# Transformer trunk layer: token mixers, memory cross-attention and convolutional gated feed-forward

A Trainium2 kernel in Tile, and a series of changes to it. Each change is traced through the code, then its result is given.

The kernel keeps activations as `[P, NT]` tiles and splits the operands of its large projections into a high and a low `F32R` part, so that `mm6` accumulates three products in PSUM. Weights come by DMA into `raw` slots, are split by ScalarE and VectorE into `wh`/`wl` pairs and are prefetched by the class `Weights`. The remaining up-projection blocks, from `WARM` to `NF - 1`, use seven combined products per block: `make` builds the weight combinations up to three steps ahead of the product in `rx` tiles, `product` multiplies them by the activation forms in `T`, and `conv` stores the gated result to `fd`. The down-projection reads `fd` back in blocks through `hidden`. Semaphores come from tracked tile accesses, and a tile whose tag has no free slot waits until an earlier tile of that tag has had its last access.

## The inputs

The reference program's inputs, by name, type and shape:

~~~text
x_prompt: float32 [1, 512, 2048]
x_sample: float32 [8, 4, 2048]
cache_mem_k: float32 [1, 8, 256, 512]
cache_mem_v: float32 [1, 8, 256, 512]
state_conv_b: float32 [1, 8, 30, 512]
state_pool: float32 [1, 8, 15, 512]
state_sconv: float32 [1, 8, 2, 512]
state_ffn_conv: float32 [1, 8, 2, 11008]
mem_prompt: float32 [1, 256, 2048]
g_mix_pre: float32 [1, 2048]
g_mix_post: float32 [1, 2048]
g_mem: float32 [1, 2048]
g_x_pre: float32 [1, 2048]
g_x_post: float32 [1, 2048]
g_ffn_pre: float32 [1, 2048]
g_ffn_post: float32 [1, 2048]
w_in: float32 [1, 2048, 4096]
w_out: float32 [1, 2048, 2048]
a_norm_g: float32 [1, 512]
a_ws: float32 [1, 4, 128, 128]
a_bs: float32 [1, 4, 128]
b_conv_w: float32 [1, 31, 512]
b_conv_b: float32 [1, 512]
b_gn_g: float32 [1, 512]
b_gn_b: float32 [1, 512]
c_lin: float32 [1, 4, 128, 128]
c_scale: float32 [1, 512]
d_conv_w: float32 [1, 3, 512]
w_xq: float32 [1, 2048, 512]
w_xk: float32 [1, 2048, 512]
w_xv: float32 [1, 2048, 512]
w_xo: float32 [1, 512, 2048]
w_up: float32 [1, 2048, 11008]
f_conv_w: float32 [1, 3, 11008]
w_down: float32 [1, 5504, 2048]
~~~

## The kernel

This version passes the check below. Parts that the changes do not touch are left out, as marked.

~~~python
from contextlib import ExitStack
import numpy as np
import concourse.bass as bass
import concourse.tile as tile
from concourse import bacc, mybir
from concourse._compat import with_exitstack
from concourse.bass_utils import run_bass_kernel_spmd
F32 = mybir.dt.float32
F32R = mybir.dt.float32r
AF = mybir.ActivationFunctionType
ALU = mybir.AluOpType
AX = mybir.AxisListType
P = 128
NP = 512
NS = 32
NT = NP + NS
HA = 256
DM = 2048
KD = DM // P
NG = 4
W31 = 31
WINS = (2, 4, 8, 16)
DFF = 5504
NF = DFF // P
LAST = ((0, 288), (288, NT))
FB = 8
BLOCKS = (8, 8, 8, 8, 7, 4)
NMEM = 256
EPS = 1e-6
RAW, WHL = 4, 8
NH = NT // 2
WARM = 6
NFORM = 7
QS = 128 ** -0.5
G_MIX_PRE, G_MIX_POST, G_MEM, G_X_PRE, G_X_POST, G_FFN_PRE, G_FFN_POST = range(7)
CV_BW, CV_BB, CV_GG, CV_GB, CV_AG, CV_CS, CV_DW = 0, 124, 128, 132, 136, 140, 144
@with_exitstack
def trunk_kernel(ctx: ExitStack, tc: tile.TileContext, I, O):
    nc = tc.nc
    dma = nc.sync.dma_start
    const = ctx.enter_context(tc.tile_pool(name="const", bufs=1))
    movp = ctx.enter_context(tc.tile_pool(name="movp", bufs=1))
    wp = ctx.enter_context(tc.tile_pool(name="wp", bufs=1))
    psm = ctx.enter_context(tc.tile_pool(name="psm", bufs=3, space=bass.MemoryType.PSUM))
    dram = ctx.enter_context(tc.tile_pool(name="dram", bufs=1, space=bass.MemoryType.DRAM))
    psa = ctx.enter_context(tc.tile_pool(name="psa", bufs=2, space=bass.MemoryType.PSUM))
    ffp = ctx.enter_context(tc.tile_pool(name="ffp", bufs=1))
    trunk = ctx.enter_context(ExitStack())
    resp = [trunk.enter_context(tc.tile_pool(name="resp", bufs=1))]
    def mov(name, dt=F32):
        return movp.tile([P, NT], dt, tag="mov", bufs=32, name=name)
    def res(name, dt=F32):
        return resp[0].tile([P, NT], dt, tag="res", bufs=16, name=name)
    def tmp(name):
        return movp.tile([P, 562], F32, tag="tmp", bufs=7, name=name)
    def mm_ps(name):
        return psm.tile([P, 1024], F32, tag="mm", name=name)
    def aux_ps(name):
        return psa.tile([P, 512], F32, tag="aux", name=name)
    def flat(ps):
        return ps[:, HA:HA + NT]
    def split(hi, lo, src, scale=None):
        if scale is None:
            nc.scalar.activation(hi, src, AF.Copy)
            nc.vector.tensor_tensor(lo, src, hi.bitcast(F32), op=ALU.subtract)
        else:
            nc.scalar.activation(hi, src, AF.Copy, scale=scale)
            nc.vector.scalar_tensor_tensor(lo, src, scale, hi.bitcast(F32), op0=ALU.mult, op1=ALU.subtract)
    def pair_tiles(name):
        return tuple(wp.tile([P, 1024], F32R, tag=f"w{x}", bufs=WHL // 2, name=f"{name}{x}") for x in "hl")
    class Weights:
        def __init__(self, ahead=WHL - 1):
            self.specs, self.held, self.made, self.used, self.ahead = [], {}, 0, 0, ahead
            self.open = None
        def add(self, src, kind="split", n=512, fresh=False):
            self.specs.append((src, kind, n, fresh))
        def pair(self, fresh):
            if self.open is None or fresh:
                self.open = pair_tiles(f"w{self.made}")
                return tuple(t[:, :512] for t in self.open)
            w, self.open = tuple(t[:, 512:] for t in self.open), None
            return w
        def fill(self, upto):
            while self.made < min(upto, len(self.specs)):
                src, kind, n, fresh = self.specs[self.made]
                if kind == "tmp":
                    raw = tmp(f"rawt{self.made}")[:, :512]
                else:
                    raw = wp.tile([P, 512], F32, tag="raw", bufs=RAW, name=f"raw{self.made}")
                dma(raw[:, :n], src)
                w = raw
                if kind == "split":
                    w = self.pair(fresh)
                elif kind == "mov":
                    w = (mov(f"wh{self.made}", F32R), mov(f"wl{self.made}", F32R))
                if kind in ("split", "mov"):
                    split(w[0][:, :n], w[1][:, :n], raw[:, :n])
                self.held[self.made] = w
                self.made += 1
        def next(self):
            self.fill(self.used + 1 + self.ahead)
            self.used += 1
            return self.held.pop(self.used - 1)
    W = Weights()
    C = Weights(RAW - 1)
    background = []
    def pause(cost):
        return cost, lambda: None
    credit = [0.0]
    def spend(budget):
        credit[0] += budget
        while background and credit[0] > 0:
            cost, f = background.pop(0)
            f()
            credit[0] -= cost
        if not background or budget > 1e6:
            credit[0] = 0.0
    HALVES = ((0, HA, 256, 512), (HA, NT, 512, 800))
    def mm6(ps, w, x, start, stop, k=0, halves=HALVES):
        wh, wl = (t[:, k * P:(k + 1) * P] for t in w)
        xh, xl = x
        for q, (a_, b_) in enumerate(((wh, xh), (wh, xl), (wl, xh))):
            for a, b, pa, pb in halves:
                nc.tensor.matmul(ps[:, pa:pb], lhsT=a_, rhs=b_[:, a:b], start=start and q == 0, stop=stop and q == 2)
    def add_project(src, ms, group, order=range(4)):
        for grp in ([ms[:group]] if group > 1 else []) + [[m] for m in (ms[group:] if group > 1 else ms)]:
            for kc in order:
                for m in grp:
                    W.add(src(m, kc))
    def project(ms, getx, evac, group, order=(0, 1, 2, 3), budget=1.2, ahead=0, at_step=None):
        seq = [kc * 4 + kk for kc in order for kk in range(4)]
        at_step = at_step or {}
        for gi, grp in enumerate(([ms[:group]] if group > 1 else []) + [[m] for m in (ms[group:] if group > 1 else ms)]):
# ... lines 134 to 158 left out
    gains = const.tile([P, 7, KD], F32, name="gains")
    dma(gains, I["gains"])
    warm = const.tile([P, 1], F32, name="warm")
    nc.gpsimd.memset(warm, 0.0)
    nc.scalar.activation(warm, warm, AF.Sigmoid)
    ident = const.tile([P, P], F32, name="ident")
    onesd = const.tile([P, P], F32, name="onesd")
    nc.gpsimd.memset(onesd, 1.0 / DM)
    mhalf = const.tile([P, 8], F32, name="mhalf")
    nc.gpsimd.memset(mhalf, -0.5)
    ss = const.tile([P, NT], F32, name="ss")
    rb = const.tile([P, NT], F32, name="rb")
    rb2 = const.tile([P, NT], F32, name="rb2")
    ss2 = rb2
    def gain(which, k):
        return gains[:, which, k:k + 1]
    def rstd_tokens(srcs, name, mean=onesd):
# ... lines 176 to 178 left out
        r = const.tile([P, 5], F32, tag="rt", bufs=3, name=f"r_{name}")
# ... lines 180 to 197 left out
    def rstd(srcs, dst, name, mean=onesd):
        r = []
        return (lambda: r.append(rstd_tokens(srcs, name, mean))), (lambda: broadcast_tokens(r[0], dst, name))
    def add_square(src, dst, first, name, eng=None):
        if first:
            nc.scalar.activation(dst, src, AF.Square)
        else:
            n = src.shape[1]
            sq = tmp(f"sq_{name}")
            nc.scalar.activation(sq[:, :n], src, AF.Square)
            (eng or nc.vector).tensor_tensor(dst, dst, sq[:, :n], op=ALU.add)
    bms = [8, 12, 9, 13, 10, 14, 11, 15]
    dms = [m for i in range(NG) for m in (20 + i, 28 + i, 24 + i)]
    yorder = (3, 0, 2, 1)
    blocks = [list(range(sum(BLOCKS[:i]), sum(BLOCKS[:i + 1]))) for i in range(len(BLOCKS))]
    win, wout, wxk, wxq = (lambda m, kc, n=n: I[n][m, kc] for n in ("w_in", "w_out", "w_xk", "w_xq"))
    wup = lambda m, kc: I["w_up"][m, kc // 2][:, kc % 2 * 512:(kc % 2 + 1) * 512]
    add_project(win, bms, 3)
    add_project(win, [4, 5, 6, 7, *dms, 0, 1, 2, 3, 16, 17, 18, 19], 1)
    add_project(wout, list(range(KD)), 3, yorder)
    add_project(wxk, list(range(NG)), 1)
    for k in range(KD):
        W.add(I["w_xv"][k])
    add_project(wxq, list(range(NG)), 3)
    for j in range(8):
        for a2 in range(2):
# ... lines 224 to 229 left out
    for m in range(KD):
        W.add(I["w_xo"][m])
    warm_up = [m for i in range(WARM) for m in (i, NF + i)]
    add_project(wup, warm_up[:-3], 3)
    add_project(wup, warm_up[-3:], 3)
    def add_down():
        for bi, blk in enumerate(blocks):
            if blk is blocks[-1]:
                for m in range(KD):
                    W.add(I["w_down"][9, m], "split" if m < WHL else "mov", fresh=m == 0)
            else:
                for ms in [range(3)] + [[m] for m in range(3, KD)]:
                    for kc in range(2):
                        for m in ms:
                            if len(blk) == FB or kc == 0:
                                W.add(I["w_down"][bi * 2 + kc, m])
                            else:
                                W.add(I["w_down_3"][m], n=3 * P)
    xs = [None] * KD
    xraw = [None] * KD
    def square_x(k):
        add_square(xraw[k], ss, k == 0, f"x{k}")
    def get_x(k):
        if xs[k] is None:
            xr = xraw[k] = res(f"x{k}")
            dma(xr, I["xT"][k])
            xs[k] = (mov(f"xh{k}", F32R), mov(f"xl{k}", F32R))
            split(*xs[k], xr, gain(G_MIX_PRE, k))
            if k > 3:
                square_x(k)
# ... lines 260 to 264 left out
    with tc.tile_pool(name="ph1", bufs=1) as ph:
        cv = ph.tile([P, 156], F32, name="cv")
        onesm = ph.tile([P, P], F32, name="onesm")
        nc.gpsimd.memset(onesm, 1.0 / P)
        def col(off, i):
            return cv[:, off + i:off + i + 1]
        def smp(t):
            return t[:, NP:NT].rearrange("p (b t) -> p b t", b=8)
        def ext_tile(name, hist, state, i):
            n = NP + hist
            if hist == 30:
                e = ph.tile([P, 814], F32, tag="extb", bufs=4, name=name)
            else:
                e = ph.tile([P, 680], F32, tag="ext", bufs=2, name=name)
# ... lines 279 to 284 left out
        def early_b(m, ps):
            hold[m] = tmp(f"b{m}")[:, :NT]
            nc.scalar.activation(hold[m], flat(ps), AF.Copy)
# ... lines 288 to 303 left out
        def mixer_b(i):
# ... lines 305 to 308 left out
            def tap(t):
                w = col(CV_BW, i * W31 + t)
                if t == W31 - 1:
                    nc.vector.tensor_scalar(acc[:, :NP], e[:, t:t + NP], w, col(CV_BB, i), op0=ALU.mult, op1=ALU.add)
                    nc.vector.tensor_scalar(accs, es[:, :, t:t + 4], w, col(CV_BB, i), op0=ALU.mult, op1=ALU.add)
                else:
                    nc.vector.scalar_tensor_tensor(acc[:, :NP], e[:, t:t + NP], w, acc[:, :NP],
                                                   op0=ALU.mult, op1=ALU.add)
                    nc.vector.scalar_tensor_tensor(accs, es[:, :, t:t + 4], w, accs, op0=ALU.mult, op1=ALU.add)
            def center():
                for a_, b_ in ((0, NP), (NP, NT)):
                    mp = aux_ps(f"bmean{i}_{a_}")
                    nc.tensor.matmul(mp[:, :b_ - a_], lhsT=onesm, rhs=acc[:, a_:b_], start=True, stop=True)
                    nc.vector.tensor_tensor(acc[:, a_:b_], acc[:, a_:b_], mp[:, :b_ - a_], op=ALU.subtract)
                got["sq"] = tmp(f"bsq{i}")[:, :NT]
                nc.scalar.activation(got["sq"], acc, AF.Square)
            def norm():
                got["r"] = rstd_tokens([got["sq"]], f"gn{i}", onesm)
            def norm2():
                broadcast_tokens(got["r"], got["sq"], f"gn{i}")
            def scaled():
                nc.vector.tensor_tensor(acc, acc, got["sq"], op=ALU.mult)
                got["sg"] = tmp(f"bsg{i}")[:, :NT]
                nc.scalar.activation(got["sg"], acc, AF.Sigmoid, scale=col(CV_GG, i), bias=col(CV_GB, i))
                nc.scalar.activation(acc, acc, AF.Identity, scale=col(CV_GG, i), bias=col(CV_GB, i))
            def gate():
                nc.vector.tensor_tensor(acc, acc, got["sg"], op=ALU.mult)
            background.extend([(0.75, lambda t=t: tap(t)) for t in reversed(range(W31))])
            background.extend([(0.5, center), pause(4.0), (0.1, norm), pause(4.0), (0.8, norm2), (0.8, scaled), pause(1.5), (0.8, gate)])
        get_x(0)
        W.fill(3)
        for k in range(1, 4):
            get_x(k)
        W.fill(6)
        dma(cv, I["cv"])
        for k in range(4):
            square_x(k)
        n1, n2 = rstd([ss], rb, "x")
        def n3():
            n2()
            for m in bms[:3]:
                evac_b(m)
        project(bms, get_x, lambda m, ps: early_b(m, ps) if m in bms[:3] else evac_b(m, ps), 3, ahead=4,
                at_step={(1, 3): n1, (1, 5): n3})
        inv = ph.tile([P, 15], F32, name="inv")
        dma(inv, I["inv"])
        clin = ph.tile([P, NG, P], F32, name="clin")
        dma(clin, I["clin"])
        wsT = ph.tile([P, NG, P], F32, name="wsT")
        dma(wsT, I["wsT"])
        bsB = ph.tile([P, NG, P], F32, name="bsB")
        dma(bsB, I["bs"].unsqueeze(0).broadcast_to((P, NG, P)))
        wsS = ph.tile([NS, NG, 8, 4], F32, name="wsS")
        dma(wsS, I["wsS"])
        bsS = ph.tile([P, NG, NS], F32, name="bsS")
        dma(bsS, I["bsS"].unsqueeze(0).broadcast_to((P, NG, NS)))
        gvB = ph.tile([NS, 512], F32, name="gvB")
        dma(gvB, I["agv"].unsqueeze(0).broadcast_to((NS, 512)))
        nc.gpsimd.affine_select(wsT, wsT, pattern=[[0, NG], [1, P]], compare_op=ALU.is_ge, fill=0.0,
                                base=0, channel_multiplier=-1)
        for h in range(NG):
            nc.gpsimd.affine_select(wsS[:, h], wsS[:, h], pattern=[[4, 8], [1, 4]], compare_op=ALU.is_ge, fill=0.0,
                                    base=0, channel_multiplier=-1)
            nc.gpsimd.affine_select(wsS[:, h], wsS[:, h], pattern=[[-4, 8], [0, 4]], compare_op=ALU.is_ge, fill=0.0,
                                    base=0, channel_multiplier=1)
        vt = [None] * NG
        zt = [None] * NG
        def evac_v(m, ps):
            i = m - 4
            vt[i] = res(f"v{i}")
            nc.vector.tensor_tensor(vt[i], flat(ps), rb, op=ALU.mult)
        def gating():
            vn = [None] * 5
            def rows(c):
# ... lines 383 to 386 left out
                st = const.tile([P, 6], F32, tag="bst", bufs=2, name=f"bst{c}")
                mv = const.tile([P, 2], F32, tag="bmv", bufs=2, name=f"bmv{c}")
                r = const.tile([P, 1], F32, tag="brs", bufs=2, name=f"brs{c}")
# ... lines 390 to 393 left out
                vn[c] = ph.tile([n, 512], F32, name=f"vn{c}")
                nc.vector.tensor_scalar(vn[c], tp[:n], mv[:n, 0:1], r[:n], op0=ALU.subtract, op1=ALU.mult)
            def mixed(h):
                zp = aux_ps(f"z{h}")
# ... lines 398 to 416 left out
        def evac_u(m, ps):
            t = tmp(f"u{m}")[:, :NT]
            nc.vector.tensor_tensor(t, flat(ps), rb, op=ALU.mult)
            nc.vector.tensor_tensor(zt[m], zt[m], t, op=ALU.mult)
            ys[m] = zt[m]
# ... lines 422 to 454 left out
        def evac_c(m, ps):
# ... lines 456 to 464 left out
            while step < w:
                nxt = ph.tile([P, 680], F32, tag="pool", bufs=2, name=f"pl{i}_{step}")
# ... lines 467 to 475 left out
            nc.vector.scalar_tensor_tensor(smp(t), cs[:, :, 15:19], 1.0 / w, es[:, :, 15:19],
                                           op0=ALU.mult, op1=ALU.subtract)
            ys[8 + i] = res(f"y{8 + i}")
            def linear():
                for a, b in ((0, NP), (NP, NT)):
                    pp = aux_ps(f"cl{i}_{a}")
                    nc.tensor.matmul(pp[:, :b - a], lhsT=clin[:, i], rhs=t[:, a:b], start=True, stop=True)
                    nc.scalar.activation(ys[8 + i][:, a:b], pp[:, :b - a], AF.Copy, scale=col(CV_CS, i))
            if i < 3:
                background[:0] = [pause(1.3), (0.1, linear)]
            else:
                last.append(linear)
        last = []
        project([16, 17, 18, 19], get_x, evac_c, 1)
# ... lines 490 to 492 left out
        while rest:
            last.append(rest.pop(0)[1])
        mix = [None] * KD
        yx = [None] * KD
        def get_y(k):
            if yx[k] is None:
                yx[k] = (mov(f"yh{k}", F32R), mov(f"yl{k}", F32R))
                split(*yx[k], ys[k])
            return yx[k]
        def evac_mix(m, ps):
            mix[m] = res(f"mix{m}")
            nc.scalar.activation(mix[m], flat(ps), AF.Copy)
            add_square(mix[m], ss, m == 0, f"m{m}")
        project([0, 1, 2], get_y, evac_mix, 3, yorder, budget=0,
                at_step={(0, 3 + i): f for i, f in enumerate(last)})
    aux16 = [trunk.enter_context(tc.tile_pool(name="aux16", bufs=1))]
    def auxu(name, dt=F32):
        return aux16[0].tile([P, NT], dt, tag="aux", bufs=16, name=name)
    att = ctx.enter_context(ExitStack())
    atp = att.enter_context(tc.tile_pool(name="att", bufs=1))
    KT = atp.tile([P, NG, NMEM], F32, name="KT")
    VV = atp.tile([P, 2, 512], F32, name="VV")
# ... lines 515 to 517 left out
    def mem_load(k):
        got[k] = tmp(f"memr{k}")[:, :NMEM]
        dma(got[k], I["memT"][k])
    def mem_tile(k):
        if k + 2 < KD:
            mem_load(k + 2)
        t = auxu(f"mem{k}", F32R)
        mems[k] = (t[:, 0:NMEM], t[:, NMEM:2 * NMEM])
        split(*mems[k], got[k], gain(G_MEM, k))
        add_square(got[k], ssm, k == 0, f"mem{k}")
    def mem_norm():
        got["rm"] = rstd_tokens([ssm], "mem")
    def mem_norm2():
        broadcast_tokens(got["rm"], rbm, "mem")
    mem_load(0)
    mem_load(1)
    background.extend([(1.0, lambda k=k: mem_tile(k)) for k in range(KD)] + [(1.0, mem_norm), (1.0, mem_norm2)])
    project(list(range(3, KD)), get_y, evac_mix, 1, yorder, budget=0.5)
    spend(1e9)
    rm = got["rm"]
# ... lines 538 to 541 left out
    def x_load(k):
        if k < KD:
            xr[k] = tmp(f"xr{k}")[:, :NT]
            dma(xr[k], I["xT"][k])
    def get_hx(k):
        if hx[k] is None:
            x_load(k + 3)
            nc.vector.tensor_tensor(mix[k], mix[k], rb, op=ALU.mult)
            nc.vector.scalar_tensor_tensor(mix[k], mix[k], gain(G_MIX_POST, k), xr[k], op0=ALU.mult, op1=ALU.add)
            hx[k] = (mov(f"hh{k}", F32R), mov(f"hl{k}", F32R))
            split(*hx[k], mix[k], gain(G_X_PRE, k))
            add_square(h1[k], ss, k == 0, f"h{k}", nc.gpsimd)
        return hx[k]
# ... lines 555 to 586 left out
    def diag4(t, j):
        return (t[:, 4 * j:4 * j + 516].rearrange("p (a c) -> p a c", c=129)[:, :, 0:P]
                .rearrange("p a (t q) -> p a t q", q=NS)[:, :, :, 0])
    def evac_q(m, ps):
        q[m] = tmp(f"q{m}")[:, :NT]
        if m < 3:
            nc.scalar.activation(q[m], flat(ps), AF.Copy, scale=QS)
        else:
            nc.vector.scalar_tensor_tensor(q[m], flat(ps), QS, rb2, op0=ALU.mult, op1=ALU.mult)
    def scale_q():
        hn2()
        for m in range(3):
            nc.vector.tensor_tensor(q[m], q[m], rb2, op=ALU.mult)
    del background[:]
    hn1, hn2 = rstd([ss], rb2, "h")
    project(list(range(NG)), get_hx, evac_q, 3, ahead=4, at_step={(1, 1): hn1, (1, 4): scale_q})
    def softmax_rows(p, sc, nq, name):
        mx = const.tile([P, 4], F32, tag="mx", bufs=2, name=f"mx_{name}")
        sm = const.tile([P, 4], F32, tag="sm", bufs=2, name=f"sm_{name}")
        nc.vector.tensor_reduce(mx[:, :nq], sc, axis=AX.X, op=ALU.max, negate=True)
        for j in range(nq):
            nc.scalar.activation(p[j], sc[:, j], AF.Exp, bias=mx[:, j:j + 1], accum_out=sm[:, j:j + 1])
        nc.vector.reciprocal(sm[:, :nq], sm[:, :nq])
        for j in range(nq):
            nc.vector.tensor_scalar(p[j], p[j], sm[:, j:j + 1], None, op0=ALU.mult)
    pTs = {}
    prs = {}
    ot = [(mov(f"oh{h}", F32R), mov(f"ol{h}", F32R)) for h in range(NG)]
    def scores(h, hf):
        sc = mm_ps(f"sc{h}_{hf}")[:, :512].rearrange("p (c m) -> p c m", c=2)
        for c in range(2):
            t = hf * HA + c * P
            nc.tensor.matmul(sc[:, c], lhsT=q[h][:, t:t + P], rhs=KT[:, h], start=True, stop=True)
        pr = mov(f"pr{h}_{hf}")
        prs[h, hf] = [pr[:, c * NMEM:(c + 1) * NMEM] for c in range(2)]
        softmax_rows(prs[h, hf], sc, 2, f"{h}_{hf}")
    def turned(h, hf):
        pTs[h, hf] = mov(f"pT{h}_{hf}")
        tp = aux_ps(f"tp{h}_{hf}")
        for mt in range(2):
            for c in range(2):
                nc.tensor.transpose(tp[:, mt * HA + c * P:mt * HA + (c + 1) * P],
                                    prs[h, hf][c][:, mt * P:(mt + 1) * P], ident)
        nc.scalar.activation(pTs[h, hf][:, :512], tp, AF.Copy)
    def values(h, hf):
        op = aux_ps(f"op{h}_{hf}")[:, :HA]
        sl = slice(hf * HA, (hf + 1) * HA)
        for mt in range(2):
            nc.tensor.matmul(op, lhsT=VV[:, mt, h * P:(h + 1) * P], rhs=pTs[h, hf][:, mt * HA:(mt + 1) * HA],
                             start=mt == 0, stop=mt == 1)
        split(ot[h][0][:, sl], ot[h][1][:, sl], op)
    sps = mm_ps("sps")
    qm = []
    def sample_queries(j):
        qm.append(mov(f"qm{j}"))
        nc.gpsimd.memset(qm[j], 0.0)
        c = NP + 16 * (j % 2)
        nc.gpsimd.tensor_copy(diag4(qm[j], j), q[j // 2][:, c:c + 16].rearrange("p (a t) -> p a t", a=4))
    def sample_scores(j):
        for a2 in range(2):
            kt = C.next()
            for a in range(2):
                c = (2 * a2 + a) * P
                nc.tensor.matmul(sps[:, :NMEM], lhsT=qm[j][:, c:c + P], rhs=kt[:, a * NMEM:(a + 1) * NMEM],
                                 start=j == 0 and a2 == 0 and a == 0, stop=j == 7 and a2 == 1 and a == 1)
    xa = [auxu(f"xa{m}") for m in range(KD)]
    def output(m, hf):
# ... lines 654 to 662 left out
        add_square(xa[m][:, a:b], ss[:, a:b], m == 0, f"xa{m}_{hf}", nc.gpsimd if m < KD - 2 else nc.vector)
        W.fill(W.used + WHL - 1)
    h2 = h1
    h2d = [dram.tile([P, NT], F32, name=f"h2_{k}") for k in range(KD)]
    fx = [None] * KD
    fx_done = set()
    def get_fx(k, hf):
        a, b = HALVES[hf][:2]
        if (k, hf) not in fx_done:
            fx_done.add((k, hf))
            if fx[k] is None:
                fx[k] = (mov(f"fxh{k}", F32R), mov(f"fxl{k}", F32R))
            nc.vector.tensor_tensor(xa[k][:, a:b], xa[k][:, a:b], rb[:, a:b], op=ALU.mult)
            nc.vector.scalar_tensor_tensor(h2[k][:, a:b], xa[k][:, a:b], gain(G_X_POST, k), h2[k][:, a:b],
                                           op0=ALU.mult, op1=ALU.add)
            split(fx[k][0][:, a:b], fx[k][1][:, a:b], h2[k][:, a:b], gain(G_FFN_PRE, k))
            add_square(h2[k][:, a:b], ss[:, a:b], k == 0, f"h2{k}_{hf}", nc.gpsimd)
            if hf == 1:
# ... lines 681 to 683 left out
    def sample_probs():
# ... lines 685 to 687 left out
        for j in range(8):
            pm.append(mov(f"pm{j}"))
            nc.gpsimd.memset(pm[j], 0.0)
            for mt, t in ((0, qm[j]), (1, pm[j])):
# ... lines 692 to 700 left out
    for j in range(8):
        if j > 5:
            C.ahead = 0
        sample_scores(j)
        W.fill(W.used + max(0, j - 1))
        for f, *a in between[j]:
            f(*a)
    s3 = mov("s3")[:, :NMEM]
    softmax_rows([s3], sps[:, :NMEM].rearrange("p (a b) -> p a b", a=1), 1, "s")
    between = {1: [(scores, 2, 1)], 3: [(scores, 3, 1)], 5: [(sample_probs,)], 7: [(turned, 0, 1)], 8: [(turned, 1, 1)],
               9: [(turned, 2, 1)], 10: [(turned, 3, 1)], 12: [(values, 0, 1)], 14: [(values, 1, 1)]}
    W.ahead = 0
    for m in range(KD):
        output(m, 0)
        for f, *a in between.get(m, ()):
            f(*a)
        if m == 13:
            C.ahead = RAW
            C.fill(C.used + C.ahead)
    W.ahead = WHL - 1
    xa1, xa2 = rstd([ss[:, :HA]], rb[:, :HA], "xa0")
    sop = aux_ps("sop")
    for j in range(8):
# ... lines 724 to 734 left out
        if j == 2:
            xa2()
            background.extend([(1.05, lambda k=k: get_fx(k, 0)) for k in range(KD)])
    so = mov("so")[:, :P]
    nc.scalar.activation(so, sop[:, :P], AF.Copy)
    values(2, 1)
# ... lines 741 to 744 left out
    for h in range(NG):
        split(*(t[:, NP:NT].rearrange("p (b t) -> p b t", b=8) for t in ot[h]), sov[:, h])
    for m in range(KD):
        output(m, 1)
# ... lines 749 to 755 left out
    fcw = ffp.tile([P, 2 * NF, 3], F32, name="fcw")
    dma(fcw, I["fcw"])
    facc = [None] * KD
    fd = [dram.tile([P, NT], F32, name=f"fd{i}") for i in range(NF)]
    def smp6(t):
        return t[:, NP + 2:562].rearrange("p (b t) -> p b t", b=8)
    def smp4(t):
        return t[:, NP:NT].rearrange("p (b t) -> p b t", b=8)
    states = {}
    def state_tiles(i):
        n = i // FB
        if n not in states:
            nb = min(FB, NF - n * FB)
            st = ffp.tile([P, FB, 2, 8, 2], F32, tag="fst", bufs=2, name=f"fst{n}")
            dma(st[:, :nb], I["st_f"][:, n * FB:n * FB + nb])
            nst = ffp.tile([P, FB, 2, 8, 2], F32, tag="fns", bufs=2, name=f"fns{n}")
            nsp = ffp.tile([P, FB, 2, 2], F32, tag="fnp", bufs=2, name=f"fnp{n}")
            states[n] = st, nst, nsp
        return states[n], i % FB
    def up_tile(m):
        gu, i = divmod(m, NF)
        (st, _, _), j = state_tiles(i)
        e = tmp(f"fe{m}")
        nc.gpsimd.memset(e[:, 0:2], 0.0)
        nc.gpsimd.tensor_copy(smp6(e)[:, :, 0:2], st[:, j, gu])
        return e
    gate = {}
    def conv(m, e):
        gu, i = divmod(m, NF)
        (_, nst, nsp), j = state_tiles(i)
        nc.gpsimd.tensor_copy(nst[:, j, gu], smp6(e)[:, :, 4:6])
        nc.gpsimd.tensor_copy(nsp[:, j, gu], e[:, NP:NP + 2])
        full = tmp(f"fa{m}")
        acc = full[:, :560]
        nc.scalar.activation(acc, e[:, 0:560], AF.Copy, scale=fcw[:, m, 0:1])
        for t in (1, 2):
            nc.vector.scalar_tensor_tensor(acc, e[:, t:560 + t], fcw[:, m, t:t + 1], acc, op0=ALU.mult, op1=ALU.add)
        if gu == 0:
            nc.scalar.activation(acc, acc, AF.Silu)
        gate[i, gu] = full
        if (i, 1 - gu) in gate:
            g, u = gate.pop((i, 0)), gate.pop((i, 1))
            f = tmp(f"f{i}")[:, :NT]
            nc.vector.tensor_tensor(f[:, :NP], u[:, :NP], g[:, :NP], op=ALU.mult)
            u, g = (t[:, NP + 2:562].rearrange("p (b t) -> p b t", b=8)[:, :, 0:4] for t in (u, g))
            nc.vector.tensor_tensor(smp4(f), u, g, op=ALU.mult)
            dma(fd[i], f)
            n, nb = i // FB, min(FB, NF - i // FB * FB)
            if i == n * FB + nb - 1:
                dma(O["ffn_s"][:, n * FB:n * FB + nb], nst[:, :nb])
                dma(O["ffn_p"][:, n * FB:n * FB + nb], nsp[:, :nb])
    early = {}
    def early_up(m, ps):
        e = early[m] = up_tile(m)
        nc.scalar.activation(e[:, 2:2 + NP], flat(ps)[:, :NP], AF.Copy)
        nc.scalar.activation(smp6(e)[:, :, 2:6], smp4(flat(ps)), AF.Copy)
    def evac_up(m, ps=None):
        e = up_tile(m) if ps else early[m]
        es = smp6(e)[:, :, 2:6]
        src, src_s = (flat(ps)[:, :NP], smp4(flat(ps))) if ps else (e[:, 2:2 + NP], es)
        nc.vector.tensor_tensor(e[:, 2:2 + NP], src, rb2[:, :NP], op=ALU.mult)
        nc.vector.tensor_tensor(es, src_s, smp4(rb2), op=ALU.mult)
        conv(m, e)
# ... lines 819 to 828 left out
        if si >= 2:
            steps.sort(key=lambda s: s[1])
        for at, (kk, g) in enumerate(steps):
            k = kc * 4 + kk
            if si >= 1 and at % 3 == 0 and todo:
                get_fx(*todo.pop(0))
            mm6(pss[g], wsv[kc][g], get_fx(k, hf), k == 0, k == KD - 1, kk, HALVES[hf:hf + 1])
            if (si, at) in hooks:
                hooks[si, at]()
            if si == 7 and kk == 3:
                early_up(grp[g], pss[g])
    def normed():
        hb2()
        for m in grp:
            evac_up(m)
    trunk.close()
    fastp = ctx.enter_context(ExitStack())
    movx = fastp.enter_context(tc.tile_pool(name="movx", bufs=1, reuse_waits="tile"))
    rawx = fastp.enter_context(tc.tile_pool(name="rawx", bufs=1, reuse_waits="tile"))
    def rx(name):
        return rawx.tile([P, 2 * NT], F32, tag="rx", bufs=8, name=name)
    taken = [0]
    def form_tile(name):
        taken[0] += 1
        if taken[0] <= 24:
            return movx.tile([P, NT], F32R, tag="movx", bufs=24, name=name)
        return mov(name, F32R)
    T = [[None] * 4 for _ in range(NFORM)]
    xa_, xb_ = {}, {}
    def halves(t):
        return t.rearrange("p (a t) -> p a t", a=2)
    def x_in(d):
        for x, o in ((xa_, 0), (xb_, 8)):
            x[d] = rx(f"x{o}_{d}")
            for j in range(2):
                dma(x[d][:, j * NT:(j + 1) * NT], h2d[2 * d + o + j])
    def x_norm(d, o, j):
        t = (xb_ if o else xa_)[d][:, j * NT:(j + 1) * NT]
        nc.vector.scalar_tensor_tensor(t, t, gain(G_FFN_PRE, 2 * d + o + j), rb2, op0=ALU.mult, op1=ALU.mult)
    def x_form(d, n, blocks_of):
        b11, b12, b21, b22, t3 = blocks_of(d)
        if n == 3:
            nc.vector.tensor_tensor(b12, b12, b11, op=ALU.subtract)
        if n == 5:
            nc.vector.tensor_tensor(t3, b22, b12, op=ALU.subtract)
        if n == 4:
            nc.vector.tensor_tensor(b22, b22, b12, op=ALU.subtract)
        if n == 6:
            nc.vector.tensor_tensor(b21, b21, b22, op=ALU.subtract)
        src = (b11, b21, b22, b12, b22, t3, b21)[n]
        T[n][d] = h, l = form_tile(f"t{n}h{d}"), form_tile(f"t{n}l{d}")
        nc.scalar.activation(halves(h), src, AF.Copy)
        nc.vector.tensor_tensor(halves(l), src, halves(h).bitcast(F32), op=ALU.subtract)
    t3s = {}
    def x_blocks(d):
        if d not in t3s:
            t3s[d] = tmp(f"t3_{d}")[:, :NT]
        a, b = halves(xa_[d]), halves(xb_[d])
        return a[:, :, :NH], a[:, :, NH:], b[:, :, :NH], b[:, :, NH:], halves(t3s[d])
    def x_work(d):
        return ([(0.1, lambda: x_in(d)), pause(3.0)] +
                [(0.75, lambda o=o, j=j: x_norm(d, o, j)) for o in (0, 8) for j in range(2)] +
                [(0.75 if n < 3 else 1.45, lambda n=n: x_form(d, n, x_blocks)) for n in (0, 1, 2, 5, 3, 4, 6)])
    x_todo = [[f for _, f in x_work(d)] for d in range(4)]
    def start_forms():
        background.extend(x_work(0) + x_work(1)[:10])
    del background[:]
    project(warm_up[3:-3], lambda k: fx[k], evac_up, 1, at_step={(0, 3): hb1, (0, 6): normed, (0, 12): start_forms})
    spend(1e9)
    late = [f for _, f in x_work(1)[10:] + x_work(2) + x_work(3)]
    steps_of = {(0, at): late[at * len(late) // 15:(at + 1) * len(late) // 15] for at in range(14)}
    steps_of[0, 13] = steps_of[0, 13] + late[14 * len(late) // 15:]
    project(warm_up[-3:], lambda k: fx[k], evac_up, 3,
            at_step={k: (lambda fs_=v: [f() for f in fs_]) for k, v in steps_of.items()})
    raws, made = {}, {}
    def load(i):
        for n, m, kh in (("A11", i, 0), ("A21", NF + i, 0), ("A22", NF + i, 1), ("A12", i, 1)):
            raws[i, n] = rx(f"{n}_{i}")[:, :1024]
            dma(raws[i, n], I["w_up"][m, kh])
    def split_form(i, n, raw):
        made[i, n] = pair_tiles(f"{n}_{i}")
        split(*made[i, n], raw)
    def make(i, n):
        def tt(out, a, b, op):
            nc.vector.tensor_tensor(out, a, b, op=op)
        if n == "S1":
            raws[i, n] = rx(f"S1_{i}")[:, :1024]
            tt(raws[i, n], raws[i, "A21"], raws[i, "A22"], ALU.add)
        if n == "S2":
            raws[i, n] = rx(f"S2_{i}")[:, :1024]
            tt(raws[i, n], raws[i, "S1"], raws[i, "A11"], ALU.subtract)
        if n == "S3":
            raws[i, n] = raws[i, "A21"]
            tt(raws[i, n], raws[i, "A11"], raws[i, "A21"], ALU.subtract)
        split_form(i, n, raws[i, n])
        if n == "A12":
            raws[i, "S4"] = raws[i, "A12"]
            tt(raws[i, "S4"], raws[i, "A12"], raws[i, "S2"], ALU.subtract)
        if n == "S2" and i + 1 < NF:
            load(i + 1)
    order = [(WARM, "A11")]
    for i in range(WARM, NF):
        order += [(i, "S1"), (i, "S2"), (i, "A12"), (i, "S3")] + [(i + 1, "A11")] * (i + 1 < NF) + [(i, "A22"), (i, "S4")]
    of_form = {"A11": 0, "A12": 1, "S4": 2, "S1": 3, "S2": 4, "S3": 5, "A22": 6}
    banks, kept, es_ = {}, {}, {}
    def keep(i, n, bank):
        kept[i, n] = wp.tile([P, 512], F32, tag="raw", bufs=RAW, name=f"{n}_{i}")[:, :NH]
        nc.scalar.activation(kept[i, n], bank, AF.Copy)
    def last_half(e, bank, add):
        nc.vector.tensor_tensor(e[:, 2 + NH:2 + NP], bank[:, :NP - NH], add[:, :NP - NH], op=ALU.add)
        nc.vector.tensor_tensor(smp6(e)[:, :, 2:6], bank[:, NP - NH:].rearrange("p (b t) -> p b t", b=8),
                                add[:, NP - NH:].rearrange("p (b t) -> p b t", b=8), op=ALU.add)
    def product(i, n):
        if n == "A11":
            ab = mm_ps(f"ab{i}")
            banks[i, "a"], banks[i, "b"] = ab[:, :NH], ab[:, 512:512 + NH]
        if n == "S1":
            banks[i, "c"] = aux_ps(f"c{i}")[:, :NH]
        bank = banks[i, {"A12": "b", "S1": "c", "S4": "c"}.get(n, "a")]
        wh, wl = made.pop((i, n))
        start = n in ("A11", "A12", "S1")
        for k in range(8):
            th, tl = (t[:, k % 2 * NH:(k % 2 + 1) * NH] for t in T[of_form[n]][k // 2])
            for q, (w, t) in enumerate(((wh, th), (wh, tl), (wl, th))):
                nc.tensor.matmul(bank, lhsT=w[:, k * P:(k + 1) * P], rhs=t, start=start and k == 0 and q == 0,
                                 stop=k == 7 and q == 2, skip_group_check=True)
        if n == "A11":
            keep(i, "t1", bank)
        elif n == "S2":
            keep(i, "u2", bank)
        elif n == "A12":
            es_[i, 0] = up_tile(i)
            nc.vector.tensor_tensor(es_[i, 0][:, 2:2 + NH], bank, kept.pop((i, "t1")), op=ALU.add)
        elif n == "S3":
            keep(i, "u3", bank)
            es_[i, 1] = up_tile(NF + i)
            last_half(es_[i, 1], banks[i, "c"], kept.pop((i, "u3")))
        elif n == "A22":
            nc.scalar.activation(es_[i, 1][:, 2:2 + NH], bank, AF.Copy)
            conv(NF + i, es_.pop((i, 1)))
        elif n == "S4":
            last_half(es_[i, 0], bank, kept.pop((i, "u2")))
            conv(i, es_.pop((i, 0)))
    load(WARM)
    todo = list(order)
    for at, (i, n) in enumerate(order):
        while len(order) - len(todo) < min(at + 4, len(order)):
            make(*todo.pop(0))
        product(i, n)
    fastp.close()
    down = ctx.enter_context(ExitStack())
    resp[0] = down.enter_context(tc.tile_pool(name="resp2", bufs=1, reuse_waits="tile"))
    aux16[0] = down.enter_context(tc.tile_pool(name="facc", bufs=1, reuse_waits="tile"))
    add_down()
    fss = {}
    def hidden(bi):
        fss[bi] = []
        for i in blocks[bi]:
            f = tmp(f"fr{i}")[:, :NT]
            dma(f, fd[i])
            fss[bi].append(tuple((res if bi == len(blocks) - 1 else mov)(f"f{x}{i}", F32R) for x in "hl"))
            split(*fss[bi][-1], f)
    hidden(0)
    for bi, blk in enumerate(blocks):
        nb = len(blk)
        if bi + 1 < len(blocks):
            hidden(bi + 1)
        fs = fss[bi]
        if bi < len(blocks) - 1:
            grp = list(range(3))
            pss = [mm_ps(f"dn{bi}_{m}") for m in grp]
            for kc in range(2):
                ws = [W.next() for m in grp]
                for kk in range(min(4, nb - kc * 4)):
                    k = kc * 4 + kk
                    for w, ps in zip(ws, pss):
                        mm6(ps, w, fs[k], k == 0, k == nb - 1, kk)
            for m in range(KD):
                if m < 3:
                    ps = pss[m]
                else:
                    ps = mm_ps(f"dn{bi}_{m}")
                    for kc in range(2):
                        w = W.next()
# ... lines 1013 to 1020 left out
        else:
# ... lines 1022 to 1024 left out
            def product(ps, q, m, k, half):
                a, b = half
                mm6(ps, wl[m], fs[k], k == 0, k == nb - 1, k, ((a, b, q * 512, q * 512 + b - a),))
            def evac_last(ps, q, m, half, last):
# ... lines 1029 to 1032 left out
                if m > 0:
                    sq = aux16[0].tile([P, 288], F32, tag="sqf", bufs=3, name=f"sqf{m}_{a}")[:, :b - a]
# ... lines 1035 to 1041 left out
            def premultiply(m, half):
                f = facc[m][:, half[0]:half[1]]
                nc.scalar.activation(f, f, AF.Copy, scale=gain(G_FFN_POST, m))
            ypair = {}
            def out(k, half, eng):
# ... lines 1047 to 1054 left out
                if n not in ypair:
                    ypair[n] = [wp.tile([P, 512], F32, tag="raw", bufs=RAW, name=f"yp{n}"), set()]
# ... lines 1057 to 1062 left out
            for half in LAST:
# ... lines 1064 to 1066 left out
                if not last:
                    pss = [mm_ps(f"dl{i}") for i in range(3)]
                    for k0, k1 in ((0, nb - 1), (nb - 1, nb)):
                        for ms in ([0, 1, 2, 3], [4, 5]) if k0 == 0 else ([0, 1, 2, 3, 4, 5],):
                            while len(wl) <= ms[-1]:
                                wl.append(W.next())
                            for k in range(k0, k1):
                                for m in ms:
# ... lines 1075 to 1080 left out
                for ms in pairs:
                    ps = mm_ps(f"dl{ms[0]}_{a}")
                    for q, m in enumerate(ms):
                        if not last:
                            wl.append(W.next())
                        for k in range(nb):
                            product(ps, q, m, k, half)
# ... lines 1088 to 1096 left out
                if not last:
                    for m in range(KD):
                        hy.append(mov(f"h2r{m}") if m < 14 else res(f"h2r{m}"))
                        dma(hy[m], h2d[m])
                norm = rstd([ss[:, a:b], *sq], rb[:, a:b], f"f{a}")
# ... lines 1102 to 1109 left out
def _pack(w, kc=4):
    k, m = w.shape
    n = k // (kc * P)
    return np.ascontiguousarray(w.reshape(n, kc, P, m // P, P).transpose(3, 0, 2, 1, 4)).reshape(m // P, n, P, kc * P)
def kernel(**inputs):
# ... lines 1115 to 1118 left out
    def chan(v, n=NG):
        v = v.reshape(v.shape[:-1] + (n, P))
        return c(np.moveaxis(np.moveaxis(v, -1, 0), -1, 1))
    def state(s, width):
        t = s.shape[1]
        o = np.zeros((NG, P, 8, width), f32)
        o[..., :t] = s.reshape(8, t, NG, P).transpose(2, 3, 0, 1)
        return o
# ... lines 1127 to 1134 left out
    ins = {
# ... lines 1136 to 1140 left out
        "inv": np.tile((1.0 / np.arange(1, 16)).astype(f32), (P, 1)),
# ... lines 1142 to 1149 left out
        "st_s": state(x["state_sconv"][0], 6),
        "st_f": c(x["state_ffn_conv"][0].reshape(8, 2, 2, NF, P).transpose(4, 3, 2, 0, 1)),
        "fcw": c(x["f_conv_w"][0].reshape(3, 2 * NF, P).transpose(2, 1, 0)),
        "cacheK": c(x["cache_mem_k"][0].reshape(2, 4, NMEM, NG, P).transpose(3, 0, 4, 1, 2)).reshape(8, P, 4 * NMEM),
        "cacheV": c(x["cache_mem_v"][0].reshape(2, 4, 2, P, NG, P).transpose(4, 0, 3, 1, 2, 5)).reshape(8, P, 4 * NMEM),
# ... lines 1155 to 1164 left out
    outs = {
        "yT": (KD, P, NT), "mem_k": (NG, P, NMEM), "mem_v": (2, P, 512),
        "conv_b_p": (NG, P, 30), "pool_p": (NG, P, 15), "sconv_p": (NG, P, 2), "ffn_p": (P, NF, 2, 2),
        "conv_b_s": (NG, P, 8, 30), "pool_s": (NG, P, 8, 15), "sconv_s": (NG, P, 8, 2), "ffn_s": (P, NF, 2, 8, 2),
        "chunk_v_s": (NS, 512),
    }
    nc = bacc.Bacc("TRN2", target_bir_lowering=False, num_devices=1, dynamic_dma_scratch_size=1024)
    I = {k: nc.dram_tensor("in_" + k, a.shape, F32, kind="ExternalInput").ap() for k, a in ins.items()}
    O = {k: nc.dram_tensor("out_" + k, s, F32, kind="ExternalOutput").ap() for k, s in outs.items()}
# ... lines 1174 to 1178 left out
    def back_p(a):
        return c(a.transpose(2, 0, 1).reshape(1, 1, a.shape[2], 512))
    def back_s(a):
        return c(a.transpose(2, 3, 0, 1).reshape(1, 8, a.shape[3], 512))
# ... lines 1183 to 1194 left out
~~~

## The check

Each version is built for the chip and then run in the instruction-level simulator with its race detector on. The run must end, and the outputs must be finite and agree with the reference within bounds. A version can fail by a data race (a PSUM bank conflict among them), a semaphore race, a deadlock, NaN or inf, wrong values, a read of memory that it has not written, or a refusal by the build. The simulator fills memory that was never written with NaN and refuses most reads of bytes that still belong to an earlier tile. Tile gives a tile its slot at its first write; tiles of one tag take their slots in the order in which the code first writes them, while other ready work may be reordered; a deadlock over slots is found when the kernel is built.

## Change 1, to the kernel above

This one passes the check and is taken as given; a later change starts from it.

~~~diff
--- before.py
+++ after.py
@@ -969,6 +969,15 @@
         elif n == "S4":
             last_half(es_[i, 0], bank, kept.pop((i, "u2")))
             conv(i, es_.pop((i, 0)))
+    fss = {0: []}
+    f_raw = []
+    def f_load(j):
+        if j % 2 == 0:
+            f_raw.append(rx(f"fr{j}"))
+        dma(f_raw[-1][:, j % 2 * NT:(j % 2 + 1) * NT], fd[blocks[0][j]])
+    def f_split(j):
+        fss[0].append(tuple(mov(f"f{x}{blocks[0][j]}", F32R) for x in "hl"))
+        split(*fss[0][-1], f_raw[j // 2][:, j % 2 * NT:(j % 2 + 1) * NT])
     load(WARM)
     todo = list(order)
     for at, (i, n) in enumerate(order):
~~~

## Change 2, on top of change 1

~~~diff
--- before.py
+++ after.py
@@ -984,12 +984,19 @@
         while len(order) - len(todo) < min(at + 4, len(order)):
             make(*todo.pop(0))
         product(i, n)
+        if i == NF - 1:
+            if n == "S1":
+                for j in range(8):
+                    f_load(j)
+            for j in {"S2": (0, 1), "A12": (2, 3), "S3": (4, 5), "A22": (6, 7)}.get(n, ()):
+                f_split(j)
+            if n == "A22":
+                add_down()
+                W.fill(W.used + 5)
     fastp.close()
     down = ctx.enter_context(ExitStack())
     resp[0] = down.enter_context(tc.tile_pool(name="resp2", bufs=1, reuse_waits="tile"))
     aux16[0] = down.enter_context(tc.tile_pool(name="facc", bufs=1, reuse_waits="tile"))
-    add_down()
-    fss = {}
     def hidden(bi):
         fss[bi] = []
         for i in blocks[bi]:
@@ -997,7 +1004,6 @@
             dma(f, fd[i])
             fss[bi].append(tuple((res if bi == len(blocks) - 1 else mov)(f"f{x}{i}", F32R) for x in "hl"))
             split(*fss[bi][-1], f)
-    hidden(0)
     for bi, blk in enumerate(blocks):
         nb = len(blk)
         if bi + 1 < len(blocks):
~~~

The change loads and splits the first down block inside the last up-projection products and prefetches five down weights there, replacing `hidden(0)`. Two things are to be checked: whether the `mov` tiles of `f_split` get slots from forms in `T` whose release does not depend on those tiles, and whether `W.fill` gets its `raw` and `pair_tiles` slots while `kept` and `made` still hold entries for `S4`.

`T` holds 56 form tiles. The first 24 go to `movx`; the other 32 fill every `mov` slot: forms 4 and 6 of `d` 1 and all seven forms of `d` 2 and 3. In block `NF - 1`, `A11`, `S1` and `S2` are the last readers of forms 0, 3 and 4, which hold 4 + 4 + 6 = 14 slots. The `f_split` calls ask for 4, 8, 12 and 16 tiles behind `S2`, `A12`, `S3` and `A22`, where 14, 18, 22 and 28 slots have had their last reader written. The matmuls of those products take their operands from `made` and `T` only, so no release needs an `f` tile. The four `f_load` tiles get `rx` slots as well: behind `S1` of the last block `make` has reached `S3`, and only the `A22` and `A12` tiles are still to be read.

At `A22` every `make` step is done and `made` holds only `S4`, one of `WHL // 2` = 4 pairs. Five weights span at most three pairs, and the `A12`, `S3` and `A22` pairs are freed by matmuls already written. `kept` holds only `u2`, one of four `raw` slots. The five loads share the other three, each freed by its own `split`. `S4` and its `last_half` read no down weight, so no circle forms.

Verdict: it passes the check.

Result: the version passed the check.

## Change 3, on top of change 2

~~~diff
--- before.py
+++ after.py
@@ -47,8 +47,12 @@
     ffp = ctx.enter_context(tc.tile_pool(name="ffp", bufs=1))
     trunk = ctx.enter_context(ExitStack())
     resp = [trunk.enter_context(tc.tile_pool(name="resp", bufs=1))]
+    mov_order, mov_at = list(range(32)), [0]
+    def mov_slot(j, name, dt=F32):
+        return movp.tile([P, NT], dt, tag=f"mov{j}", bufs=1, name=name)
     def mov(name, dt=F32):
-        return movp.tile([P, NT], dt, tag="mov", bufs=32, name=name)
+        mov_at[0] += 1
+        return mov_slot(mov_order[(mov_at[0] - 1) % 32], name, dt)
     def res(name, dt=F32):
         return resp[0].tile([P, NT], dt, tag="res", bufs=16, name=name)
     def tmp(name):
@@ -847,12 +851,13 @@
     rawx = fastp.enter_context(tc.tile_pool(name="rawx", bufs=1, reuse_waits="tile"))
     def rx(name):
         return rawx.tile([P, 2 * NT], F32, tag="rx", bufs=8, name=name)
-    taken = [0]
-    def form_tile(name):
+    taken, slots = [0], {}
+    def form_tile(n, d, x):
         taken[0] += 1
         if taken[0] <= 24:
-            return movx.tile([P, NT], F32R, tag="movx", bufs=24, name=name)
-        return mov(name, F32R)
+            return movx.tile([P, NT], F32R, tag="movx", bufs=24, name=f"t{n}{x}{d}")
+        slots[n, d, x] = mov_order[mov_at[0] % 32]
+        return mov(f"t{n}{x}{d}", F32R)
     T = [[None] * 4 for _ in range(NFORM)]
     xa_, xb_ = {}, {}
     def halves(t):
@@ -876,7 +881,7 @@
         if n == 6:
             nc.vector.tensor_tensor(b21, b21, b22, op=ALU.subtract)
         src = (b11, b21, b22, b12, b22, t3, b21)[n]
-        T[n][d] = h, l = form_tile(f"t{n}h{d}"), form_tile(f"t{n}l{d}")
+        T[n][d] = h, l = form_tile(n, d, "h"), form_tile(n, d, "l")
         nc.scalar.activation(halves(h), src, AF.Copy)
         nc.vector.tensor_tensor(halves(l), src, halves(h).bitcast(F32), op=ALU.subtract)
     t3s = {}
@@ -912,23 +917,20 @@
         def tt(out, a, b, op):
             nc.vector.tensor_tensor(out, a, b, op=op)
         if n == "S1":
-            raws[i, n] = rx(f"S1_{i}")[:, :1024]
-            tt(raws[i, n], raws[i, "A21"], raws[i, "A22"], ALU.add)
+            raws[i, "S"] = rx(f"S_{i}")[:, :1024]
+            tt(raws[i, "S"], raws[i, "A21"], raws[i, "A22"], ALU.add)
         if n == "S2":
-            raws[i, n] = rx(f"S2_{i}")[:, :1024]
-            tt(raws[i, n], raws[i, "S1"], raws[i, "A11"], ALU.subtract)
+            tt(raws[i, "S"], raws[i, "S"], raws[i, "A11"], ALU.subtract)
         if n == "S3":
-            raws[i, n] = raws[i, "A21"]
-            tt(raws[i, n], raws[i, "A11"], raws[i, "A21"], ALU.subtract)
-        split_form(i, n, raws[i, n])
+            tt(raws[i, "A21"], raws[i, "A11"], raws[i, "A21"], ALU.subtract)
+        split_form(i, n, raws[i, {"S1": "S", "S2": "S", "S3": "A21", "S4": "A12"}.get(n, n)])
         if n == "A12":
-            raws[i, "S4"] = raws[i, "A12"]
-            tt(raws[i, "S4"], raws[i, "A12"], raws[i, "S2"], ALU.subtract)
+            tt(raws[i, "A12"], raws[i, "A12"], raws[i, "S"], ALU.subtract)
         if n == "S2" and i + 1 < NF:
             load(i + 1)
-    order = [(WARM, "A11")]
+    order = [(WARM, "A11"), (WARM, "S1")]
     for i in range(WARM, NF):
-        order += [(i, "S1"), (i, "S2"), (i, "A12"), (i, "S3")] + [(i + 1, "A11")] * (i + 1 < NF) + [(i, "A22"), (i, "S4")]
+        order += [(i, "S2"), (i, "A12"), (i, "S3")] + [(i + 1, "A11"), (i + 1, "S1")] * (i + 1 < NF) + [(i, "A22"), (i, "S4")]
     of_form = {"A11": 0, "A12": 1, "S4": 2, "S1": 3, "S2": 4, "S3": 5, "A22": 6}
     banks, kept, es_ = {}, {}, {}
     def keep(i, n, bank):
@@ -969,6 +971,8 @@
         elif n == "S4":
             last_half(es_[i, 0], bank, kept.pop((i, "u2")))
             conv(i, es_.pop((i, 0)))
+    early_free = [(n, d) for n in (0, 3, 4, 1) for d in range(4) if (n, d, "h") in slots]
+    late_free = [(n, d) for n in (5, 6, 2) for d in range(4) if (n, d, "h") in slots]
     fss = {0: []}
     f_raw = []
     def f_load(j):
@@ -976,7 +980,7 @@
             f_raw.append(rx(f"fr{j}"))
         dma(f_raw[-1][:, j % 2 * NT:(j % 2 + 1) * NT], fd[blocks[0][j]])
     def f_split(j):
-        fss[0].append(tuple(mov(f"f{x}{blocks[0][j]}", F32R) for x in "hl"))
+        fss[0].append(tuple(mov_slot(slots[(*early_free[j], x)], f"f{x}{blocks[0][j]}", F32R) for x in "hl"))
         split(*fss[0][-1], f_raw[j // 2][:, j % 2 * NT:(j % 2 + 1) * NT])
     load(WARM)
     todo = list(order)
@@ -993,6 +997,8 @@
             if n == "A22":
                 add_down()
                 W.fill(W.used + 5)
+    mov_order[:] = [slots[(*nd, x)] for nd in early_free + late_free for x in "hl"]
+    mov_at[0] = 16
     fastp.close()
     down = ctx.enter_context(ExitStack())
     resp[0] = down.enter_context(tc.tile_pool(name="resp2", bufs=1, reuse_waits="tile"))
~~~

The change gives each `mov` slot its own tag in a fixed rotation, steers `f_split` and later tiles through `slots` and `mov_order`, and adopts the shared `S` with an earlier `S1`. Two things are to be checked: whether each `mov` tile is released without needing the tile 32 calls later, including while `ot` is live, and whether the forms in `early_free` are fully read when `f_split` takes their slots.

`mov` now gives call number k the slot of call k - 32, each tag with `bufs=1`. `ot` makes eight calls, `oh0` to `ol3`. Behind them come eight `qm`, eight `pr`, the four `pT` of half 0, `s3` and `pm0` to `pm2`: 24 calls. `pm3` is thus 32 calls behind `oh0` and needs its slot; `pm4` to `pm7` need those of `ol0` to `oh2`, and `pT0_1` that of `ol2`.

`sample_probs` runs at `m` 5 of the first `output` loop. `oh0` is unfinished there: `values(0, 1)` at 12 and the `split` from `sov[:, h]` still write it. `values(0, 1)` reads `pT0_1`, which waits for `ol2`. `ol2` waits for `values(2, 1)`, which reads `pT2_1`, which waits for `ol3`. `ol3` waits for its sample columns, computed from the probabilities placed in `pm`, and `pm3` waits for `oh0`. The circle is closed.

At the second place, `f_split` takes forms 0 behind `S2`, forms 3 behind `A12`, and forms 4 and 1 later, each behind its last product. That place holds, but the slots deadlock earlier.

Verdict: it deadlocks.

Result: the version deadlocked.

~~~text
DeadlockException: Deadlock detected!
Tile fst2_13979 (needed by I-13980, InstDMACopy from kernel.py::774) is waiting for a slot of tag 'fst' of pool 'ffp' (bufs=2); all of that tag's slots are held by fst0_9953, fst1_12005.
Tile pm3_8533 (needed by I-8534, InstMemset from kernel.py::694) is waiting for a slot of tag 'mov0' of pool 'movp' (bufs=1); all of that tag's slots are held by oh0_8108.
Tile pm4_8537 (needed by I-8538, InstMemset from kernel.py::694) is waiting for a slot of tag 'mov1' of pool 'movp' (bufs=1); all of that tag's slots are held by ol0_8109.
Tile pm5_8541 (needed by I-8542, InstMemset from kernel.py::694) is waiting for a slot of tag 'mov2' of pool 'movp' (bufs=1); all of that tag's slots are held by oh1_8110.
[cut]
~~~

## Change 4, on top of change 2

~~~diff
--- before.py
+++ after.py
@@ -912,23 +912,20 @@
         def tt(out, a, b, op):
             nc.vector.tensor_tensor(out, a, b, op=op)
         if n == "S1":
-            raws[i, n] = rx(f"S1_{i}")[:, :1024]
-            tt(raws[i, n], raws[i, "A21"], raws[i, "A22"], ALU.add)
+            raws[i, "S"] = rx(f"S_{i}")[:, :1024]
+            tt(raws[i, "S"], raws[i, "A21"], raws[i, "A22"], ALU.add)
         if n == "S2":
-            raws[i, n] = rx(f"S2_{i}")[:, :1024]
-            tt(raws[i, n], raws[i, "S1"], raws[i, "A11"], ALU.subtract)
+            tt(raws[i, "S"], raws[i, "S"], raws[i, "A11"], ALU.subtract)
         if n == "S3":
-            raws[i, n] = raws[i, "A21"]
-            tt(raws[i, n], raws[i, "A11"], raws[i, "A21"], ALU.subtract)
-        split_form(i, n, raws[i, n])
+            tt(raws[i, "A21"], raws[i, "A11"], raws[i, "A21"], ALU.subtract)
+        split_form(i, n, raws[i, {"S1": "S", "S2": "S", "S3": "A21", "S4": "A12"}.get(n, n)])
         if n == "A12":
-            raws[i, "S4"] = raws[i, "A12"]
-            tt(raws[i, "S4"], raws[i, "A12"], raws[i, "S2"], ALU.subtract)
+            tt(raws[i, "A12"], raws[i, "A12"], raws[i, "S"], ALU.subtract)
         if n == "S2" and i + 1 < NF:
             load(i + 1)
-    order = [(WARM, "A11")]
+    order = [(WARM, "A11"), (WARM, "S1")]
     for i in range(WARM, NF):
-        order += [(i, "S1"), (i, "S2"), (i, "A12"), (i, "S3")] + [(i + 1, "A11")] * (i + 1 < NF) + [(i, "A22"), (i, "S4")]
+        order += [(i, "S2"), (i, "A12"), (i, "S3")] + [(i + 1, "A11"), (i + 1, "S1")] * (i + 1 < NF) + [(i, "A22"), (i, "S4")]
     of_form = {"A11": 0, "A12": 1, "S4": 2, "S1": 3, "S2": 4, "S3": 5, "A22": 6}
     banks, kept, es_ = {}, {}, {}
     def keep(i, n, bank):
~~~

The change computes `S1` and `S2` in one tile `S` and moves `S1` ahead of the previous block's `A22` and `S4`, which also moves the `f_load` calls earlier. Two things are to be checked: whether the four `f_load` tiles get `rx` slots without blocking the remaining `make` steps, and whether each in-place update of `S`, `A21` and `A12` follows all reads of the old value.

The `f_load` calls now stand behind the product `S1` of block `NF - 1`, with `A22` and `S4` of block `NF - 2` still to be multiplied. `make` is three steps further and has finished both of those and `S2` of the last block. Block `NF - 2` thus needs no `rx` tile any more, while `A11`, `A21`, `A22`, `A12` and `S` of the last block hold five of eight slots. Three load tiles fit. The fourth can take the slot of `S`, which the next step, `A12`, reads last, if no other is free before; the remaining steps `A12`, `S3`, `A22` and `S4` request weight pairs and no `rx` tile, so none waits for a load.

Within a block `split_form` reads the sum in `S` before `S2` replaces it. `A12` is split before `S`, now the `S2` value, is subtracted from it. `S1` has read `A21` before `S3` overwrites it, and nothing rewrites `A11`. The tracked dependencies hold every VectorE update behind the ScalarE and VectorE reads of `split`. The two overlapping `c` tiles fill the two `aux` slots, and `S1` of block `i + 2` asks for a third only behind `S4` of block `i`, the last reader of `c{i}`.

Verdict: it passes the check.

Result: the version passed the check.
